# A change to a kernel

A Trainium2 kernel in Tile. Each change is traced through the code before it is run; then its result is given, and at the end why.

## The inputs

From the reference program:

~~~python
D_MODEL = 2048
BATCH = 1
SEQ = 256
DEPTH = 2
HEAD_DIM = 128
ROPE_THETA = 10000.0
NORM_EPS = 1e-6
NEG_INF = -1e30
BIG = 1e9
Q_BLOCK = 128
NSA_HEADS = 4
MLA_HEADS = 6
DIL_HEADS = 6
MIX_WIDTH = (NSA_HEADS + MLA_HEADS + DIL_HEADS) * HEAD_DIM
CMP_LEN = 32
CMP_STRIDE = 16
CMP_HIDDEN = 128
SLC_BLOCK = 64
SLC_TOPK = 16
NSA_WINDOW = 512
Q_LORA = 512
KV_LORA = 512
QK_NOPE = 128
QK_ROPE = 64
V_HEAD = 128
DIL_PATTERNS = ((128, 1), (512, 4), (2048, 16))
MEM_LEN = 256
XATTN_HEADS = 4
XATTN_DIM = XATTN_HEADS * HEAD_DIM
D_FF = 4 * D_MODEL
NSA_Q_W = NSA_HEADS * HEAD_DIM
NSA_KV_W = 6 * HEAD_DIM
NSA_GATE_W = 3 * NSA_HEADS
DIL_W = 3 * DIL_HEADS * HEAD_DIM
IN_SPLITS = (NSA_Q_W, NSA_KV_W, NSA_GATE_W, Q_LORA, KV_LORA, QK_ROPE, DIL_W)
D_IN = NSA_Q_W + NSA_KV_W + NSA_GATE_W + Q_LORA + KV_LORA + QK_ROPE + DIL_W
kernel_name = 'hybrid_nsa_mla_dilated_trunk'
_drawn_inputs = setup_inputs
def setup_inputs(seed: int = 0) -> dict:
    key = jax.random.key(seed)
    keys = list(jax.random.split(key, 32))
    it = iter(keys)
    def w(shape, fan_in):
        return jax.random.normal(next(it), shape, jnp.float32) * fan_in ** -0.5
    def gain(n):
        return 1.0 + 0.05 * jax.random.normal(next(it), (DEPTH, n), jnp.float32)
    x = jax.random.normal(next(it), (BATCH, SEQ, D_MODEL), jnp.float32)
    mem = jax.random.normal(next(it), (BATCH, MEM_LEN, D_MODEL), jnp.float32)
    offset = jax.random.randint(next(it), (BATCH, 1), 0, 4096, dtype=jnp.int32)
    positions = offset + jnp.arange(SEQ, dtype=jnp.int32)[None, :]
    return {
        'x': x,
        'mem': mem,
        'positions': positions,
        'g_mix_pre': gain(D_MODEL),
        'w_in': w((DEPTH, D_MODEL, D_IN), D_MODEL),
        'cmp_pos_emb': w((DEPTH, CMP_LEN, HEAD_DIM), 4),
        'w_cmp_k1': w((DEPTH, CMP_LEN * HEAD_DIM, CMP_HIDDEN), CMP_LEN * HEAD_DIM),
        'w_cmp_k2': w((DEPTH, CMP_HIDDEN, HEAD_DIM), CMP_HIDDEN),
        'w_cmp_v1': w((DEPTH, CMP_LEN * HEAD_DIM, CMP_HIDDEN), CMP_LEN * HEAD_DIM),
        'w_cmp_v2': w((DEPTH, CMP_HIDDEN, HEAD_DIM), CMP_HIDDEN),
        'g_q_lora': gain(Q_LORA),
        'g_kv_lora': gain(KV_LORA),
        'w_uq': w((DEPTH, Q_LORA, MLA_HEADS * (QK_NOPE + QK_ROPE)), Q_LORA),
        'w_ukv': w((DEPTH, KV_LORA, MLA_HEADS * (QK_NOPE + V_HEAD)), KV_LORA),
        'w_out': w((DEPTH, MIX_WIDTH, D_MODEL), MIX_WIDTH),
        'g_mix_post': gain(D_MODEL),
        'g_mem_pre': gain(D_MODEL),
        'g_mem_kv': gain(D_MODEL),
        'w_xq': w((DEPTH, D_MODEL, XATTN_DIM), D_MODEL),
        'w_xkv': w((DEPTH, D_MODEL, 2 * XATTN_DIM), D_MODEL),
        'w_xo': w((DEPTH, XATTN_DIM, D_MODEL), XATTN_DIM),
        'g_mem_post': gain(D_MODEL),
        'g_mlp_pre': gain(D_MODEL),
        'w_up': w((DEPTH, D_MODEL, D_FF), D_MODEL),
        'w_down': w((DEPTH, D_FF, D_MODEL), D_FF),
        'g_mlp_post': gain(D_MODEL),
    }
def setup_inputs(seed=0):
    import zlib
    import numpy as np
    out = dict(_drawn_inputs(seed))
    spreads = {}
    factors = {'g_q_lora': 3.583}
    for name, (base, spread) in spreads.items():
        noise = np.random.default_rng([zlib.crc32(name.encode()), seed]).standard_normal(out[name].shape)
        drawn = base * np.exp(spread * noise) if base else spread * noise
        out[name] = __import__('jax').numpy.asarray(drawn.astype(out[name].dtype))
    for name, factor in factors.items():
        out[name] = (out[name] * factor).astype(out[name].dtype)
    return out
~~~

## The kernel

This version passes the check below. Parts that the changes do not touch are left out, as marked.

~~~python
import heapq
import math
from contextlib import ExitStack
import numpy as np
import concourse.bass as bass
import concourse.tile as tile
from concourse import mybir
from concourse._compat import with_exitstack
from concourse.masks import make_identity
F32 = mybir.dt.float32
F32R = mybir.dt.float32r
I32 = mybir.dt.int32
AF = mybir.ActivationFunctionType
OP = mybir.AluOpType
AX = mybir.AxisListType
D = 2048
S = 256
DEPTH = 2
DFF = 8192
EPS = 1e-6
NEG = -1e30
SC = 128 ** -0.5
SC_MLA = 192 ** -0.5
NCMP = 15
C_Q, C_KV, C_CQ, C_CKV, C_KR, C_DQ, C_DK, C_DV = 0, 512, 1292, 1804, 2316, 2380, 3148, 3916
# ... lines 26 to 33 left out
    def dil(q0, k0):
        d = (q0 + p[:, None]) - (k0 + p[None, :])
        n = (d <= 128).astype(int) + (d % 4 == 0) + (d % 16 == 0)
        ok = (d >= 0) & (n > 0)
        return np.where(ok, np.log(np.maximum(n, 1)) / SC, NEG)
# ... lines 39 to 41 left out
    for tb in range(2):
# ... lines 43 to 48 left out
    def __init__(self, dmas, nk, n, gains, passes):
        self.dmas, self.nk, self.n, self.gains, self.left = dmas, nk, n, gains, passes
        self.h = self.l = self.raw = None
        self.pool = False
        self.done_at = None
class Panel:
    def __init__(self, units, n, kts):
        self.units, self.n, self.kts = units, n, kts
class Part:
    def __init__(self, gen, eng, part):
        self.gen, self.eng, self.part = gen, eng, part
    def __getattr__(self, name):
        f = getattr(self.eng, name)
        def call(*a, **k):
            r = f(*a, **k)
            self.gen.track(self.part, name, a, k)
            return r
        return call
class Core:
    def __init__(self, gen, nc):
        self.tensor = Part(gen, nc.tensor, "pe")
        self.scalar = Part(gen, nc.scalar, "act")
        self.vector = Part(gen, nc.vector, "dve")
        self.gpsimd = Part(gen, nc.gpsimd, "pool")
        self.sync = Part(gen, nc.sync, "dma")
AP = bass.AP
def blocks(ap):
    name = ap.tensor.name
    dims = list(ap.ap)
    o = ap.offset % dims[0][0] if dims[0][0] else ap.offset
    offs = [o]
    for step, num in dims[1:-1]:
        if step >= 64 and num > 1:
            offs = [x + step * i for x in offs for i in range(num)]
        else:
            dims[-1] = (dims[-1][0], dims[-1][1] + step * num // max(dims[-1][0], 1))
    last = (dims[-1][1] - 1) * dims[-1][0] if len(dims) > 1 else 0
    return {(name, b) for x in offs for b in range(x // 128, (x + last) // 128 + 1)}
class Gen:
    WBUF = 8
    RAW = 5
    AHEAD = 7
    LAG = 1.2
    TB = 45
    MARGIN = 0.3
    WARM = 7
    T_MORE = 30.0
    T_TAB = 30.0
    def __init__(self, ctx, tc, io):
        self.tc, self.nc, self.io = tc, Core(self, tc.nc), io
        self.clk = dict(pe=0.0, act=0.0, dve=0.0, pool=0.0, dma=0.0)
        self.rd, self.bank = {}, {}
# ... lines 101 to 103 left out
        self.ready = set()
        self.units = []
        self.nconv = self.ndma = self.ncur = 0
        self.const = ctx.enter_context(tc.tile_pool(name="const", bufs=1))
        self.rawp = ctx.enter_context(tc.tile_pool(name="raw", bufs=self.RAW))
        self.wp = ctx.enter_context(tc.tile_pool(name="w", bufs=self.WBUF))
        self.xp = ctx.enter_context(tc.tile_pool(name="xt", bufs=4))
        self.tp = ctx.enter_context(tc.tile_pool(name="t", bufs=self.TB))
        self.sp = ctx.enter_context(tc.tile_pool(name="s", bufs=40))
        self.pp = ctx.enter_context(tc.tile_pool(name="ps", bufs=8, space=bass.MemoryType.PSUM))
        ctx.enter_context(tc.manual_schedule())
    def tt(self, shape=(512,), dt=F32):
        self.seq += 1
        return self.tp.tile([128] + list(shape), dt, tag="t", name=f"t{self.seq}")
    def st(self, n=16):
        self.seq += 1
        return self.sp.tile([128, 16], F32, tag="s", name=f"s{self.seq}")
    def ps(self):
        self.seq += 1
        return self.pp.tile([128, 512], F32, tag="ps", name=f"p{self.seq}")
    @property
    def t(self):
        return self.clk["pe"]
    @t.setter
    def t(self, v):
        self.clk["pe"] = v
    def ready_at(self, *aps):
        return max((self.rd.get(b, 0.0) for ap in aps for b in blocks(ap)), default=0.0)
    def track(self, part, name, a, k):
# ... lines 133 to 173 left out
        for x in outs:
            for b in blocks(x):
                self.rd[b] = end + lat
    def spawn(self, gen, delay=0.0):
        self.seq += 1
        heapq.heappush(self.heap, (self.t + delay, self.seq, gen))
    def when(self, *aps):
        return max(0.0, self.ready_at(*aps) + self.MARGIN - self.t)
    def run_side(self):
        again = []
        while self.heap and self.heap[0][0] <= self.t:
            _, _, g = heapq.heappop(self.heap)
            try:
                d = next(g)
            except StopIteration:
                continue
            self.seq += 1
            again.append((self.t + d, self.seq, g))
        for a in again:
            heapq.heappush(self.heap, a)
    def tick(self):
        self.pump()
        self.run_side()
    def require(self, flag):
        n = 0
        while flag not in self.ready:
            self.t = max(self.t + 0.02, self.heap[0][0] if self.heap else 0.0)
            self.pump()
            self.run_side()
            n += 1
            assert n < 2000, flag
    def wait(self, *flags):
        while not all(f in self.ready for f in flags):
            yield 0.3
# ... lines 208 to 226 left out
    def load(self, u):
        self.seq += 1
        u.raw = self.rawp.tile([128, 2, 512], F32, tag="raw", name=f"r{self.seq}")
        if self.ndma >= self.RAW:
            self.dep = self.units[self.ndma - self.RAW].conv_at
        for sel, ap in u.dmas:
            self.nc.sync.dma_start(sel(u.raw), ap)
        self.dep = 0.0
    def convert(self, u):
        nc = self.nc
        self.seq += 1
        u.h = self.wp.tile([128, 2, 512], F32R, tag="wh", name=f"h{self.seq}")
        u.l = self.wp.tile([128, 2, 512], F32R, tag="wl", name=f"l{self.seq}")
# ... lines 240 to 259 left out
    def gain_col(self, i):
        return self.gT[:, i:i + 1]
# ... lines 262 to 274 left out
    def feed(self):
        while self.ndma < len(self.units) and self.ndma < self.nconv + self.RAW:
            self.load(self.units[self.ndma])
            self.ndma += 1
    def use(self, u):
        i = self.units.index(u, max(0, self.ncur - 16))
        self.ncur = max(self.ncur, i)
        while u.h is None:
            self.convert(self.units[self.nconv])
            self.nconv += 1
            self.feed()
        return u.h, u.l
    def drop(self, u):
        u.left -= 1
        if u.left == 0:
            u.done_at = self.t
            u.h = u.l = None
    def mm3(self, o, ah, al, bh, bl, first, last):
        mm = self.nc.tensor.matmul
        mm(o, ah, bh, start=first, stop=False, skip_group_check=True)
        mm(o, ah, bl, start=False, stop=False, skip_group_check=True)
        mm(o, al, bh, start=False, stop=last, skip_group_check=True)
    def gemm_a(self, panel, lhs, tbs=(0, 1), banks=None):
        n = panel.n
        if banks is None:
            banks = {tb: self.ps() for tb in tbs}
        total = sum(u.nk for u in panel.units)
        i = 0
        for u in panel.units:
            for tb in tbs:
                lhs(u.kt, tb)
            h, l = self.use(u)
            for k in range(u.nk):
                for tb in tbs:
                    xh, xl = lhs(u.kt + k, tb)
                    self.mm3(banks[tb][:, :n], xh, xl, h[:, k, :n], l[:, k, :n], i == 0, i == total - 1)
                i += 1
                if k == u.nk - 1:
                    self.drop(u)
                self.tick()
        return banks
# ... lines 316 to 336 left out
    def gemm_w(self, panel, nblk, mov, both):
# ... lines 338 to 355 left out
        return banks
    def part_mean(self, ssq, scale):
        nc = self.nc
        nc.vector.tensor_reduce(ssq[:, 4:5], ssq[:, 0:3], axis=AX.X, op=OP.add)
        nc.vector.tensor_scalar(ssq[:, 4:5], ssq[:, 4:5], scale, EPS, op0=OP.mult, op1=OP.add)
# ... lines 361 to 368 left out
        def vyy():
            if eng is None and n == 1:
                e.scalar_tensor_tensor(t, y, v, y, op0=OP.mult, op1=OP.mult)
            else:
                e.tensor_mul(t, y, y)
                e.tensor_mul(t, t, v)
# ... lines 375 to 387 left out
    def mean_eps(self, out, ssq, n):
        nc = self.nc
        if ssq.shape[-1] > 1:
            nc.vector.tensor_reduce(out, ssq, axis=AX.X, op=OP.add)
            nc.vector.tensor_scalar(out, out, 1.0 / n, EPS, op0=OP.mult, op1=OP.add)
        else:
            nc.vector.tensor_scalar(out, ssq, 1.0 / n, EPS, op0=OP.mult, op1=OP.add)
    def square_sum(self, src, out):
        self.nc.scalar.activation(self.junk[:, :src.shape[-1]], src, AF.Square, accum_out=out)
    def setup(self):
        nc, io = self.nc, self.io
        c = self.const
        self.cst = c.tile([128, K_END], F32, name="cst")
        graw, graw3 = self.tt()[:, :128], self.tt()[:, :128]
        graw2 = self.tt()[:, :128]
        self.gT = c.tile([128, 208], F32, name="gT")
        self.junk = c.tile([128, 512], F32, name="junk")
# ... lines 405 to 426 left out
        posi = c.tile([128, 4], I32, name="posi")
# ... lines 428 to 434 left out
        for tb in range(2):
            self.spawn(self.first_x(tb))
        def more():
            yield self.T_MORE
            yield self.when(graw2, graw3)
            b = self.ps()
            nc.tensor.transpose(b[:, 128:224], graw3[0:96, :], self.ident[0:96, 0:96])
            nc.scalar.activation(self.gT[:, 32:128], b[:, 128:224], AF.Copy)
            nc.tensor.transpose(b[:, :80], graw2[0:80, :], self.ident[0:80, 0:80])
            nc.scalar.activation(self.gT[:, 128:208], b[:, :80], AF.Copy)
            yield self.T_TAB
            self.tables()
        self.spawn(more())
    def g_index(self, which, l):
        return {"mix": 0, "mem": 32, "kv": 64, "mlp": 96}[which] + 16 * l
    def g_lora(self, which, l):
        return 128 + 64 + {"q": 0, "kv": 8}[which] + 4 * l
    def pos_emb(self, l):
        return self.gT[:, 128 + 32 * l:128 + 32 * l + 32]
    def tables(self):
        nc, c = self.nc, self.const
        posf = c.tile([128, 4], F32, name="posf")
# ... lines 457 to 460 left out
        W = 192
# ... lines 462 to 489 left out
        self.cos = c.tile([128, 3, 128], F32, name="cosd")
        self.sin = c.tile([128, 3, 128], F32, name="sind")
        self.cos_r = c.tile([128, 2, 64], F32, name="cosr")
        self.sin_r = c.tile([128, 2, 64], F32, name="sinr")
# ... lines 494 to 506 left out
    def new_xt(self):
        self.seq += 1
        self.XT = [self.xp.tile([128, 4, 2, 256], F32R, tag="xt", name=f"xt{self.seq}_{c}") for c in range(4)]
        self.rs = self.st()
        self.ep = self.seq
        return self.XT
    def xlhs(self, ep):
        XT = self.XT
        def f(kt, tb):
            self.require(("x", ep, kt // 4, tb))
            a = slice(tb * 128, tb * 128 + 128)
            return XT[kt // 4][:, kt % 4, 0, a], XT[kt // 4][:, kt % 4, 1, a]
        return f
    def xmov(self):
        XT = self.XT
        return lambda kt: (XT[kt // 4][:, kt % 4, 0, :], XT[kt // 4][:, kt % 4, 1, :])
    def xboth(self):
        XT = self.XT
        return lambda kt: XT[kt // 4][:, kt % 4, :, :]
    def x_transpose(self, XT, tb, c):
        b = self.ps()
        for j in range(4):
            self.nc.tensor.transpose(b[:, j * 128:j * 128 + 128], self.H[tb][c][:, j * 128:j * 128 + 128], self.ident)
        v = b.rearrange("p (k t) -> p k t", k=4)
        a = slice(tb * 128, tb * 128 + 128)
        self.nc.scalar.activation(XT[c][:, :, 0, a], v, AF.Copy)
        def low():
            self.nc.vector.tensor_sub(XT[c][:, :, 1, a], v, XT[c][:, :, 0, a].bitcast(F32))
        return low
    def h_rstd(self, tb, rs, ep):
        q = self.st()
        for c in range(4):
            self.square_sum(self.H[tb][c], q[:, c:c + 1])
        v = self.st()
        self.mean_eps(v[:, 0:1], q[:, 0:4], D)
        self.rsqrt(rs[:, tb:tb + 1], v[:, 0:1], self.nc.gpsimd)
        self.ready.add(("rs", ep, tb))
    def first_x(self, tb):
        XT, rs, ep = self.XT0
        for c in range(4):
            yield self.when(self.H[tb][c])
            low = self.x_transpose(XT, tb, c)
            low()
            self.ready.add(("x", ep, c, tb))
        self.h_rstd(tb, rs, ep)
    def chain(self, tb, yg, ssq, XT, rs, ep, r2=None, late=0.0):
        nc = self.nc
        v, s = self.st(), self.st()
        scale = 1.0 / D if r2 is None else r2[:, 2 + tb:3 + tb]
        nc.vector.scalar_tensor_tensor(v[:, 0:1], ssq[:, 3:4], scale, ssq[:, 4:5], op0=OP.mult, op1=OP.add)
        self.rsqrt(s[:, 0:1], v[:, 0:1], times=None if r2 is None else r2[:, tb:tb + 1])
        def upd(c):
            if c in self.UPD_POOL:
                nc.gpsimd.tensor_scalar(yg[c], yg[c], s[:, 0:1], None, op0=OP.mult)
                nc.gpsimd.tensor_add(self.H[tb][c], self.H[tb][c], yg[c])
                return
            nc.vector.scalar_tensor_tensor(self.H[tb][c], yg[c], s[:, 0:1], self.H[tb][c], op0=OP.mult, op1=OP.add)
# ... lines 564 to 584 left out
    def load_post(self, g, l):
        ts = []
        for c in range(4):
            t = self.tt()
            src = self.io[g][l:l + 1, c * 512:c * 512 + 512]
            self.nc.sync.dma_start(t, bass.AP(tensor=src.tensor, offset=src.offset, ap=[[0, 128], [1, 512]]))
            ts.append(t)
        return ts
    def y_evac(self, bank, g, ssq):
        y = self.tt()
        self.square_sum(bank, ssq)
        self.nc.vector.tensor_mul(y, bank, g)
        return y
    def rope(self, src, cos, sin, n, d, pr=slice(0, 128)):
        nc = self.nc
        hf = d // 2
        a, b = self.tt(), self.tt()
        av = a[:, :n * d].rearrange("p (h d) -> p h d", d=d)[pr]
        bv = b[:, :n * d].rearrange("p (h d) -> p h d", d=d)[pr]
        m = cos.shape[0]
        nc.vector.tensor_mul(av, src, cos[:, None, :].to_broadcast([m, n, d]))
        nc.vector.tensor_mul(bv[:, :, 0:hf], src[:, :, hf:d], sin[:, None, 0:hf].to_broadcast([m, n, hf]))
        nc.vector.tensor_mul(bv[:, :, hf:d], src[:, :, 0:hf], sin[:, None, hf:d].to_broadcast([m, n, hf]))
        nc.vector.tensor_add(av, av, bv)
        return a, av
    def transpose_group(self, srcs, parts=128):
        nc = self.nc
        b = self.ps()
        for j, s in enumerate(srcs):
            nc.tensor.transpose(b[:parts, j * 128:j * 128 + 128], s, self.ident)
        t = self.tt((4, 128))
        n = len(srcs) * 128
        nc.scalar.activation(t.rearrange("p a b -> p (a b)")[:parts, :n], b[:parts, :n], AF.Copy)
        return t
    def scores(self, terms, mask, scale, gate=None):
        nc = self.nc
        b = self.ps()
        for i, (qb, kb) in enumerate(((0, 0), (1, 0), (1, 1))):
            for j, (q, k) in enumerate(terms):
                nc.tensor.matmul(b[:, i * 128:i * 128 + 128], q(qb), k(kb), start=(j == 0), stop=(j == len(terms) - 1))
        e = self.tt()
        m = self.st()
        for qb, (a, z) in enumerate(((0, 128), (128, 384))):
            nc.vector.tensor_tensor_reduce(e[:, a:z], b[:, a:z], mask[:, a:z], op0=OP.add, op1=OP.max, scale=1.0,
                                           scalar=-3e38, accum_out=m[:, qb:qb + 1])
        nc.vector.tensor_scalar(m[:, 2:4], m[:, 0:2], -scale, None, op0=OP.mult)
        for qb, (a, z) in enumerate(((0, 128), (128, 384))):
            nc.scalar.activation(e[:, a:z], e[:, a:z], AF.Exp, scale=scale, bias=m[:, 2 + qb:3 + qb],
                                 accum_out=m[:, 4 + qb:5 + qb])
        nc.vector.reciprocal(m[:, 6:8], m[:, 4:6])
        if gate is not None:
            nc.vector.tensor_mul(m[:, 6:8], m[:, 6:8], gate)
        for qb, (a, z) in enumerate(((0, 128), (128, 384))):
            nc.vector.tensor_scalar(e[:, a:z], e[:, a:z], m[:, 6 + qb:7 + qb], None, op0=OP.mult)
        return e
    def probs_t(self, e):
        nc = self.nc
        b = self.ps()
        for i in range(3):
            nc.tensor.transpose(b[:, i * 128:i * 128 + 128], e[:, i * 128:i * 128 + 128], self.ident)
        p = self.tt()
        nc.scalar.activation(p[:, :384], b[:, :384], AF.Copy)
        return p
    def split_out(self, o, key):
        t = self.tt((2, 256), F32R)
        self.nc.scalar.activation(t[:, 0, :], o, AF.Copy)
        self.nc.vector.tensor_sub(t[:, 1, :], o, t[:, 0, :].bitcast(F32))
        self.OT[key] = t
        self.ready.add(("o", self.layer, key))
    def pv(self, o, p, v, first, last):
        mm = self.nc.tensor.matmul
        mm(o, v(0), p[:, 0:256], start=first, stop=False)
        mm(o[:, 128:256], v(1), p[:, 256:384], start=False, stop=last)
    def head(self, key, terms, v, mask, scale, lane):
        e = self.scores(terms, mask, scale)
        yield self.when(e)
        p = self.probs_t(e)
        yield self.when(p)
        o = self.ps()[:, :256]
        self.pv(o, p, v, True, True)
        self.split_out(o, key)
        yield 0.3
    def lane(self, gens):
        for g in gens:
            yield from g
    def plan_layer(self, l):
        io, P = self.io, {}
        w = io["w_in"][l]
        gm = self.g_index("mix", l)
        pl = lambda c0, n, passes=1: self.plan(w, 0, 16, c0, n, gain=gm, passes=passes)
        P["cq"] = pl(C_CQ, 512, 2 if l else 1)
        P["ckv"] = pl(C_CKV, 512)
        P["krq"] = pl(C_KR, 448)
        if l == 0:
            for m in range(DEPTH):
# ... lines 680 to 683 left out
        def strided(off, width, cnt, step):
            def f(v):
                out = []
                for k in range(2):
                    src = v[:, k, off - off % step:off - off % step + cnt * step] \
                        .rearrange("p (h d) -> p h d", d=step)[:, :, off % step:off % step + width]
                    sel = lambda t, k=k: t[:, k, :cnt * width].rearrange("p (h d) -> p h d", d=width)
                    out.append((sel, src))
                return out
            return f
# ... lines 694 to 697 left out
        for i in range(3):
            P["ukv", i] = self.plan(io["w_ukv"][l], 0, 4, 512 * i, 512, gain=gk)
        P["kc"] = pl(C_KV, 384)
        P["vs"] = pl(C_KV + 384, 396)
        us = []
        for r in range(0, 32, 4):
            d = []
            for j, nm in enumerate(("w_cmp_k1", "w_cmp_v1")):
                src = io[nm][l][r * 128:(r + 4) * 128, :].rearrange("(r p) n -> p r n", p=128)
                d.append((lambda t, j=j: t.rearrange("p a b -> p (a b)").rearrange("p (r j n) -> p r j n", j=2, n=128)[:, :, j, :], src))
            u = Unit(d, 2, 512, None, 1)
            u.kt = r
# ... lines 710 to 736 left out
    UPD_POOL = (3,)
    ON_POOL = (5,)
    XO_POOL = (1, 3, 5)
    def proj_evac(self, bank, n, tb, rs, ep):
        self.require(("rs", ep, tb))
        t = self.tt()
        self.nc.scalar.activation(t[:, :n], bank[:, :n], AF.Copy, scale=rs[:, tb:tb + 1])
        return t
# ... lines 745 to 764 left out
    def split_tiles(self):
        return [[self.tt((2, 256), F32R) for _ in range(2)] for _ in range(2)]
# ... lines 767 to 770 left out
        for tb in range(2):
# ... lines 772 to 774 left out
        for tb in range(2):
# ... lines 776 to 781 left out
        for tb in range(2):
# ... lines 783 to 800 left out
    def cross_kv(self, P):
        nc = self.nc
        self.KV = []
        def mov(kt):
            self.require(("mem", kt // 2))
            h, lo = self.MT[kt // 2]
            return h[:, kt % 2, :], lo[:, kt % 2, :]
        def lhs(kt, tb):
            h, lo = self.MT[kt // 2]
            a = slice(tb * 128, tb * 128 + 128)
            return h[:, kt % 2, a], lo[:, kt % 2, a]
        for m in range(DEPTH):
            banks = self.gemm_b(P["xk", m], 4, mov)
            K = []
# ... lines 815 to 819 left out
            V = []
# ... lines 821 to 826 left out
    def mixer(self, l, P):
        nc = self.nc
        self.layer = l
        ep, rs = self.ep, self.rs
        lhs = self.xlhs(ep)
        self.OT = {}
        caus = self.cst[:, K_CAUS:K_CAUS + 384]
        dilm = self.cst[:, K_DIL:K_DIL + 384]
        L = {}
        cqT = self.split_tiles()
        b = {} if l else self.gemm_a(P["cq"], lhs)
        for tb in range(2):
            if l:
                b = self.gemm_a(P["cq"], lhs, (tb,))
            def cq_task(b=b, tb=tb):
                yield from self.wait(("rs", ep, tb))
                t = self.proj_evac(b[tb], 512, tb, rs, ep)
                yield from self.lora_norm(t, tb, "cq", cqT)
# ... lines 845 to 849 left out
        for tb in range(2):
# ... lines 851 to 853 left out
        krq = [self.proj_evac(b[tb], 448, tb, rs, ep) for tb in range(2)]
        qd0 = {}
        kpe = self.tt((2, 128))
        def krq_task():
            yield from self.wait("tables")
            for tb in range(2):
                a, av = self.rope(krq[tb][:, 64:448].rearrange("p (h d) -> p h d", d=128), self.cos[:, tb, :],
# ... lines 861 to 874 left out
        def low_lhs(T, name):
            def f(kt, tb):
                self.require((name, l, tb))
                a = slice(tb * 128, tb * 128 + 128)
                return T[0][kt // 2][:, kt % 2, a], T[1][kt // 2][:, kt % 2, a]
            return f
        def low_mov(T, name):
            def f(kt):
                self.require((name, l, 0))
                self.require((name, l, 1))
                return T[0][kt // 2][:, kt % 2, :], T[1][kt // 2][:, kt % 2, :]
            return f
        b = self.gemm_a(P["uqp"], low_lhs(cqT, "cq"))
        qpe = {}
        qp_raw = []
        for tb in range(2):
# ... lines 891 to 893 left out
        def qpe_task():
            yield from self.wait("tables")
            for tb in range(2):
                a, av = self.rope(qp_raw[tb][:, :384].rearrange("p (h d) -> p h d", d=64), self.cos_r[:, tb, :],
                                  self.sin_r[:, tb, :], 6, 64)
                yield self.when(a)
                qpe[tb] = self.transpose_group([a[:, j * 128:j * 128 + 128] for j in range(3)])
                yield 0.3
            self.ready.add(("qpe", l))
        self.spawn(qpe_task())
        qn, kn, vm = [], [], []
        def pair_evac(b, n):
            t = self.tt((2, 256))
            nc.scalar.activation(t.rearrange("p a b -> p (a b)")[:, :n], b[:, :n], AF.Copy)
            return t
        for i in range(2):
            b = self.gemm_b(P["uqn%d" % i], 3, low_mov(cqT, "cq"))
            qn.append(pair_evac(b[0], 512))
            qn.append(pair_evac(b[1], 256))
        qn_of = {0: (0, 0), 1: (0, 1), 2: (1, 0), 3: (2, 0), 4: (2, 1), 5: (3, 0)}
        cqT = None
        mv, lh = low_mov(ckT, "ckv"), low_lhs(ckT, "ckv")
        for i in range(3):
            pn = P["ukv", i]
            bk, bv = self.ps(), self.ps()
            for u in pn.units:
                h, lo = self.use(u)
                for k in range(2):
# ... lines 922 to 924 left out
                    for j in range(2):
                        o = bk[:, j * 256:j * 256 + 256]
                        c = slice(j * 256, j * 256 + 128)
                        nc.tensor.matmul(o, h[:, k, c], xh, start=f and j == 0, stop=False, skip_group_check=True)
                        nc.tensor.matmul(o, h[:, k, c], xl, start=False, stop=False, skip_group_check=True)
                        nc.tensor.matmul(o, lo[:, k, c], xh, start=False, stop=z and j == 1, skip_group_check=True)
                    for tb in range(2):
                        sh, sl = lh(kt, tb)
                        hv = h[:, k, :].rearrange("p (j e d) -> p j e d", j=2, e=2)[:, :, 1, :]
                        lv = lo[:, k, :].rearrange("p (j e d) -> p j e d", j=2, e=2)[:, :, 1, :]
                        o = bv[:, tb * 256:tb * 256 + 256].rearrange("p (j d) -> p j d", j=2)
                        self.mm3(o, sh, sl, hv, lv, f and tb == 0, z and tb == 1)
                    if k == 1:
                        self.drop(u)
                    self.tick()
            kn.append(pair_evac(bk, 512))
            vm.append(pair_evac(bv, 512))
            self.ready.add(("ukv", l, i))
        ckT = None
        def mla_head(hd):
            yield from self.wait(("ukv", l, hd // 2), ("qpe", l), ("krq", l))
            qt, qi = qn_of[hd]
            yield self.when(qn[qt], kn[hd // 2], qpe[0], qpe[1], kpe)
            hf = 64 * (hd % 2)
            tn = (lambda tb: qn[qt][:, qi, tb * 128:tb * 128 + 128],
                  lambda kb: kn[hd // 2][:, hd % 2, kb * 128:kb * 128 + 128])
            tp = (lambda tb: qpe[tb][hf:hf + 64, hd // 2, :], lambda kb: kpe[hf:hf + 64, kb, :])
            v = lambda kb: vm[hd // 2][:, kb, (hd % 2) * 128:(hd % 2) * 128 + 128]
            yield from self.head(4 + hd, [tn, tp], v, caus, SC_MLA, 0)
        self.spawn(self.lane([mla_head(h) for h in (0, 2, 4)]))
        self.spawn(self.lane([mla_head(h) for h in (1, 3, 5)]), 2.0)
        b = self.gemm_a(P["kc"], lhs)
        kc = [self.proj_evac(b[tb], 384, tb, rs, ep) for tb in range(2)]
        X = {}
        def cmp_task():
            yield self.when(*kc)
            bt = self.ps()
            for e in range(2):
                for tb in range(2):
                    nc.tensor.transpose(bt[:, e * 256 + tb * 128:e * 256 + tb * 128 + 128],
                                        kc[tb][:, e * 128:e * 128 + 128], self.ident)
            pe = self.pos_emb(l)
            for hf in range(2):
                x = self.tt((16, 32))
                if hf:
                    nc.vector.memset(x.rearrange("p r (e c) -> p r e c", e=2)[:, :, :, 15:16], 0.0)
                n = 15 if hf else 16
                for e in range(2):
                    src = bt[:, e * 256:e * 256 + 256].rearrange("p (c r) -> p r c", r=16)[:, :, hf:hf + n]
                    nc.vector.tensor_add(x[:, :, e * 16:e * 16 + n], src,
                                         pe[:, hf * 16:hf * 16 + 16][:, :, None].to_broadcast([128, 16, n]))
                xh, xl = self.tt((16, 32), F32R), self.tt((16, 32), F32R)
                nc.scalar.activation(xh, x, AF.Copy)
                nc.vector.tensor_sub(xl, x, xh.bitcast(F32))
                X[hf] = (xh, xl)
                yield 1.0
            self.ready.add(("cmpx", l))
        self.spawn(cmp_task())
        kT = {}
        b = self.gemm_a(P["vs"], lhs)
        vs = [self.proj_evac(b[tb], 396, tb, rs, ep) for tb in range(2)]
        gates = self.st()
        gates2 = self.st()
        gt = [gates, gates2]
        v_sw = vs
        def ks_task():
            yield from self.wait("tables")
            for tb in range(2):
                g = gt[tb][:, 0:12]
                nc.scalar.activation(g, vs[tb][:, 384:396], AF.Exp, scale=-1.0)
                nc.vector.tensor_scalar(g, g, 1.0, None, op0=OP.add)
                nc.vector.reciprocal(g, g)
# ... lines 997 to 1017 left out
        X = None
# ... lines 1019 to 1021 left out
        cm = {}
        def cmp2():
# ... lines 1024 to 1047 left out
            nc.scalar.activation(kk[0:15, 0:128], bk[0:15, 0:128], AF.Copy)
            yield from self.wait("tables")
            a, av = self.rope(kk[0:15, 0:128].rearrange("p (h d) -> p h d", d=128), self.cos[0:15, 2, :],
                              self.sin[0:15, 2, :], 1, 128, slice(0, 15))
# ... lines 1052 to 1060 left out
        nqT = {}
        pc = {}
        def nq_task():
            for tb in range(2):
                a, av = self.rope(nq[tb].rearrange("p (h d) -> p h d", d=128), self.cos[:, tb, :],
                                  self.sin[:, tb, :], 4, 128)
                yield self.when(a)
                nqT[tb] = self.transpose_group([a[:, j * 128:j * 128 + 128] for j in range(4)])
                yield 0.3
            self.ready.add(("nqT", l))
            yield from self.wait(("cmp", l))
            yield self.when(nqT[0], nqT[1], cm["k"], cm["v"])
            bs = self.ps()
            for tb in range(2):
                for j in range(4):
                    o = (tb * 4 + j) * 16
                    nc.tensor.matmul(bs[:, o:o + 15], nqT[tb][:, j, :], cm["k"], start=True, stop=True)
            e = self.tt((2, 256))
            ev = e[:, 0, 0:128].rearrange("p (g c) -> p g c", c=16)[:, :, 0:15]
            e4 = e[:, 0, 0:128].rearrange("p (t h c) -> p t h c", t=2, c=16)[:, :, :, 0:15]
            sv = bs[:, 0:128].rearrange("p (t h c) -> p t h c", t=2, c=16)[:, :, :, 0:15]
            pp = self.tt((2, 256))
            nc.vector.memset(pp[:, 0, :], 0.0)
            pv4 = pp[:, 0, :].rearrange("p (t h c) -> p t h c", t=2, c=32)[:, :, :, 0:15]
            pv3 = pp[:, 0, :].rearrange("p (g c) -> p g c", c=32)[:, :, 0:15]
            madd = self.cst[:, K_CADD:K_CADD + 32].rearrange("p (t c) -> p t c", t=2)[:, :, 0:15]
            m01 = self.cst[:, K_C01:K_C01 + 32].rearrange("p (t c) -> p t c", t=2)[:, :, 0:15]
            m = self.st()
            m2 = self.st()
            for tb in range(2):
                nc.vector.tensor_add(e4[:, tb], sv[:, tb], madd[:, tb, None, :].to_broadcast([128, 4, 15]))
            nc.vector.tensor_reduce(m[:, 0:8], ev, axis=AX.X, op=OP.max)
            nc.vector.tensor_sub(ev, ev, m[:, 0:8][:, :, None].to_broadcast([128, 8, 15]))
            nc.scalar.activation(ev, ev, AF.Exp, scale=SC)
            nc.vector.tensor_reduce(m[:, 8:16], ev, axis=AX.X, op=OP.add)
            nc.vector.reciprocal(m2[:, 0:8], m[:, 8:16])
            for tb in range(2):
                nc.vector.tensor_mul(m2[:, 4 * tb:4 * tb + 4], m2[:, 4 * tb:4 * tb + 4],
                                     gt[tb][:, 0:12].rearrange("p (h g) -> p h g", g=3)[:, :, 0])
                nc.vector.tensor_mul(e4[:, tb], e4[:, tb], m01[:, tb, None, :].to_broadcast([128, 4, 15]))
            nc.vector.tensor_mul(pv3, ev, m2[:, 0:8][:, :, None].to_broadcast([128, 8, 15]))
            yield self.when(pp)
            bt = self.ps()
            for tb in range(2):
                nc.tensor.transpose(bt[:, tb * 128:tb * 128 + 128], pp[:, 0, tb * 128:tb * 128 + 128], self.ident)
            nc.scalar.activation(pp[:, 1, :], bt[:, 0:256], AF.Copy)
            pc["t"] = pp[:, 1, :]
            self.ready.add(("pc", l))
        self.spawn(nq_task())
        def nsa_head(hd):
            yield from self.wait(("nqT", l), ("kT", l))
            gb = self.st()
            yield self.when(*[t[b] for t in (nqT, kT) for b in range(2)])
            for br in range(2):
                for tb in range(2):
                    nc.vector.tensor_copy(gb[:, 2 * br + tb:2 * br + tb + 1], gt[tb][:, 3 * hd + 1 + br:3 * hd + 2 + br])
            q = lambda tb: nqT[tb][:, hd, :]
            es = []
            for br in range(2):
                es.append(self.scores([(q, lambda kb, br=br: kT[kb][:, br, :])], caus, SC, gate=gb[:, 2 * br:2 * br + 2]))
                yield 1.0
            ps_ = []
            for br in range(2):
                yield self.when(es[br])
                ps_.append(self.probs_t(es[br]))
            yield from self.wait(("pc", l))
            yield self.when(ps_[0], ps_[1], pc["t"])
            o = self.ps()[:, :256]
            self.pv(o, ps_[0], lambda kb: vs[kb][:, 0:128], True, False)
            self.pv(o, ps_[1], lambda kb: vs[kb][:, 256:384], False, False)
            nc.tensor.matmul(o, cm["v"][32 * hd:32 * hd + 15, :], pc["t"][32 * hd:32 * hd + 15, :], start=False, stop=True)
            self.split_out(o, hd)
            yield 0.3
        self.spawn(self.lane([nsa_head(h) for h in (0, 2)]))
        self.spawn(self.lane([nsa_head(h) for h in (1, 3)]), 2.5)
        def rot_task(raw, out, flag):
            for tb in range(2):
                a, av = self.rope(raw[tb][:, :384].rearrange("p (h d) -> p h d", d=128), self.cos[:, tb, :],
                                  self.sin[:, tb, :], 3, 128)
                yield self.when(a)
                out[tb] = self.transpose_group([a[:, j * 128:j * 128 + 128] for j in range(3)])
                yield 0.3
            self.ready.add(flag)
        def dil_head(g, j, qT, kTd, v):
            yield from self.wait(("dq", l, g), ("dk", l, g), ("dv", l, g))
            yield self.when(*[t[b] for t in (qT, kTd, v) for b in range(2)])
            yield from self.head(10 + 3 * g + j, [(lambda tb: qT[tb][:, j, :], lambda kb: kTd[kb][:, j, :])],
                                 lambda kb: v[kb][:, j * 128:j * 128 + 128], dilm, SC, 0)
        qT = qd0
        self.ready.add(("dq", l, 0))
        for g in range(2):
            kTd, v = {}, {}
            if g:
                qT = {}
                b = self.gemm_a(P["dq1"], lhs)
                raw = [self.proj_evac(b[tb], 384, tb, rs, ep) for tb in range(2)]
                self.spawn(rot_task(raw, qT, ("dq", l, 1)))
            b = self.gemm_a(P["dk%d" % g], lhs)
            raw = [self.proj_evac(b[tb], 384, tb, rs, ep) for tb in range(2)]
            self.spawn(rot_task(raw, kTd, ("dk", l, g)))
            b = self.gemm_a(P["dv%d" % g], lhs)
            for tb in range(2):
                v[tb] = self.proj_evac(b[tb], 384, tb, rs, ep)
            self.ready.add(("dv", l, g))
            self.spawn(self.lane([dil_head(g, j, qT, kTd, v) for j in (0, 2)]))
            self.spawn(self.lane([dil_head(g, 1, qT, kTd, v)]), 2.0)
        raw = kTd = v = qT = None
        post = self.load_post("g_mix_post", l)
        def olhs(kt, tb):
            self.require(("o", l, kt))
            t = self.OT[kt]
            a = slice(tb * 128, tb * 128 + 128)
            return t[:, 0, a], t[:, 1, a]
        self.out_proj([P["wo", p] for p in range(4)], olhs, post)
        self.OT = None
    def out_proj(self, panels, lhs, post):
        ssq = [self.st(), self.st()]
        yg = [[None] * 4, [None] * 4]
        for p in range(3):
            b = self.gemm_a(panels[p], lhs)
            for tb in range(2):
                yg[tb][p] = self.y_evac(b[tb], post[p], ssq[tb][:, p:p + 1])
        XT = self.new_xt()
        for tb in range(2):
            self.part_mean(ssq[tb], 1.0 / D)
        for tb in range(2):
            b = self.gemm_a(panels[3], lhs, (tb,))
            yg[tb][3] = self.y_evac(b[tb], post[3], ssq[tb][:, 3:4])
            self.spawn(self.chain(tb, yg[tb], ssq[tb], XT, self.rs, self.ep))
            self.run_side()
    def xattn(self, l, P):
        nc = self.nc
        self.layer = l
        ep, rs = self.ep, self.rs
        lhs = self.xlhs(ep)
        K, V = self.KV[l]
        OH = [[self.tt((4, 128), F32R) for _ in range(2)] for _ in range(2)]
        def att(tb, bank):
            q = self.tt()
            nc.scalar.activation(q, bank, AF.Copy)
            yield self.when(q)
            qT = self.transpose_group([q[:, j * 128:j * 128 + 128] for j in range(4)])
            yield from self.wait(("rs", ep, tb))
            yield self.when(qT)
            sr = self.st()
            nc.vector.tensor_scalar(sr[:, 0:1], rs[:, tb:tb + 1], SC, None, op0=OP.mult)
            E, B = [], []
            m = self.st()
            for pr in range(2):
                b = self.ps()
                for j in range(2):
                    nc.tensor.matmul(b[:, j * 256:j * 256 + 256], qT[:, 2 * pr + j, :],
                                     K[pr][:, j, :], start=True, stop=True)
                B.append(b)
            for pr in range(2):
                a = slice(2 * pr, 2 * pr + 2)
# ... lines 1217 to 1231 left out
            PT = []
# ... lines 1233 to 1252 left out
        for tb in range(2):
# ... lines 1254 to 1257 left out
        XT = self.new_xt()
        for tb in range(2):
# ... lines 1260 to 1270 left out
    def mlp(self, l, P, last):
        nc = self.nc
        ep, rs = self.ep, self.rs
        lhs, mov, both = self.xlhs(ep), self.xmov(), self.xboth()
        y = [[None] * 4, [None] * 4]
        ssq = [self.st(), self.st()]
        def relu2(banks, pair):
            r = self.tt((2, 256))
            for j in range(2):
                nc.scalar.activation(r[:, j, :], banks[j][:, 256:512], AF.Copy)
            for j in range(2):
                nc.vector.tensor_add(r[:, j, :], banks[j][:, 0:256], r[:, j, :])
            nc.vector.scalar_tensor_tensor(r, r, 0.0, r, op0=OP.max, op1=OP.mult)
            h, lo = pair
            nc.scalar.activation(h, r, AF.Copy)
            nc.vector.tensor_sub(lo, r, h.bitcast(F32))
# ... lines 1287 to 1302 left out
        for q in range(4):
# ... lines 1304 to 1316 left out
            if q == 3:
                post = self.load_post("g_mlp_post", l)
                XT = None if last else self.new_xt()
# ... lines 1320 to 1323 left out
            def hlhs(kt, tb):
                if q == 0:
                    self.require(("up0", l, tb))
                h, lo = hid[kt // 2]
                a = slice(tb * 128, tb * 128 + 128)
                return h[:, kt % 2, a], lo[:, kt % 2, a]
            def evac(tb, p, bank):
                if q == 0:
                    y[tb][p] = self.tt()
                    nc.scalar.activation(y[tb][p], bank, AF.Copy)
                else:
                    nc.vector.tensor_add(y[tb][p], y[tb][p], bank)
                if q == 3:
                    self.square_sum(y[tb][p], ssq[tb][:, p:p + 1])
                    yg = self.tt()
                    nc.vector.tensor_mul(yg, y[tb][p], post[p])
                    y[tb][p] = yg
# ... lines 1341 to 1353 left out
    def run(self):
# ... lines 1355 to 1357 left out
        XT = self.new_xt()
# ... lines 1359 to 1370 left out
def trunk_kernel(ctx: ExitStack, tc: tile.TileContext, io):
    Gen(ctx, tc, io).run()
_INS = ["x", "mem", "positions", "g_mix_pre", "w_in", "cmp_pos_emb", "w_cmp_k1", "w_cmp_k2", "w_cmp_v1", "w_cmp_v2",
        "g_q_lora", "g_kv_lora", "w_uq", "w_ukv", "w_out", "g_mix_post", "g_mem_pre", "g_mem_kv", "w_xq", "w_xkv",
        "w_xo", "g_mem_post", "g_mlp_pre", "w_up", "w_down", "g_mlp_post"]
_OUTS = [((1, S, D), "float32")]
def kernel(**inputs):
# ... lines 1378 to 1383 left out
    for name, a in data.items():
        arrays[f"in_{name}_dram"] = a
        io[name] = nc.dram_tensor(f"in_{name}_dram", a.shape, mybir.dt.from_np(a.dtype), kind="ExternalInput").ap()
    for i, (shape, dtype) in enumerate(_OUTS):
        io["out"] = nc.dram_tensor(f"out_{i}_dram", shape, mybir.dt.from_np(np.dtype(dtype)), kind="ExternalOutput").ap()
# ... lines 1389 to 1393 left out
~~~

## The check

Each version is built for the chip and then run in the instruction-level simulator with its race detector on. The run must end, and the outputs must be finite and agree with the reference within bounds. A version can fail by a data race, a semaphore race, a deadlock, NaN or inf, wrong values, a read of memory that it has not written, or a refusal by the build. The simulator fills memory that was never written with NaN and refuses most reads of bytes that still belong to an earlier tile. Tile gives a tile its slot at its first write; tiles of one tag take their slots in the order in which the code first writes them, while other ready work may be reordered; a deadlock over slots is found when the kernel is built.

## Change 1, to the kernel above

~~~diff
--- before.py
+++ after.py
@@ -645,24 +645,34 @@
         p = self.tt()
         nc.scalar.activation(p[:, :384], b[:, :384], AF.Copy)
         return p
-    def split_out(self, o, key):
-        t = self.tt((2, 256), F32R)
-        self.nc.scalar.activation(t[:, 0, :], o, AF.Copy)
-        self.nc.vector.tensor_sub(t[:, 1, :], o, t[:, 0, :].bitcast(F32))
-        self.OT[key] = t
-        self.ready.add(("o", self.layer, key))
+    def split_out(self, o, keys):
+        n = len(keys)
+        if n == 1:
+            t = self.tt((2, 256), F32R)
+            th, tl = t[:, 0:1, :], t[:, 1:2, :]
+        else:
+            th, tl = self.tt((2, 256), F32R), self.tt((2, 256), F32R)
+        v = o[:, 0:256 * n].rearrange("p (a b) -> p a b", b=256)
+        self.nc.scalar.activation(th, v, AF.Copy)
+        self.nc.vector.tensor_sub(tl, v, th.bitcast(F32))
+        for j, key in enumerate(keys):
+            self.OT[key] = (th[:, j, :], tl[:, j, :])
+            self.ready.add(("o", self.layer, key))
     def pv(self, o, p, v, first, last):
         mm = self.nc.tensor.matmul
         mm(o, v(0), p[:, 0:256], start=first, stop=False)
         mm(o[:, 128:256], v(1), p[:, 256:384], start=False, stop=last)
-    def head(self, key, terms, v, mask, scale, lane):
-        e = self.scores(terms, mask, scale)
-        yield self.when(e)
-        p = self.probs_t(e)
-        yield self.when(p)
-        o = self.ps()[:, :256]
-        self.pv(o, p, v, True, True)
-        self.split_out(o, key)
+    def heads(self, hs, mask, scale):
+        es = [self.scores(terms, mask, scale) for _, terms, _ in hs]
+        yield self.when(*es)
+        ps = [self.probs_t(e) for e in es]
+        yield self.when(*ps)
+        for i in range(0, len(hs), 2):
+            o = self.ps()
+            two = hs[i:i + 2]
+            for j, (_, _, v) in enumerate(two):
+                self.pv(o[:, 256 * j:256 * j + 256], ps[i + j], v, True, True)
+            self.split_out(o, [key for key, _, _ in two])
         yield 0.3
     def lane(self, gens):
         for g in gens:
@@ -941,18 +951,18 @@
             vm.append(pair_evac(bv, 512))
             self.ready.add(("ukv", l, i))
         ckT = None
-        def mla_head(hd):
-            yield from self.wait(("ukv", l, hd // 2), ("qpe", l), ("krq", l))
-            qt, qi = qn_of[hd]
-            yield self.when(qn[qt], kn[hd // 2], qpe[0], qpe[1], kpe)
-            hf = 64 * (hd % 2)
-            tn = (lambda tb: qn[qt][:, qi, tb * 128:tb * 128 + 128],
-                  lambda kb: kn[hd // 2][:, hd % 2, kb * 128:kb * 128 + 128])
-            tp = (lambda tb: qpe[tb][hf:hf + 64, hd // 2, :], lambda kb: kpe[hf:hf + 64, kb, :])
-            v = lambda kb: vm[hd // 2][:, kb, (hd % 2) * 128:(hd % 2) * 128 + 128]
-            yield from self.head(4 + hd, [tn, tp], v, caus, SC_MLA, 0)
-        self.spawn(self.lane([mla_head(h) for h in (0, 2, 4)]))
-        self.spawn(self.lane([mla_head(h) for h in (1, 3, 5)]), 2.0)
+        def mla_heads(i):
+            yield from self.wait(("ukv", l, i), ("qpe", l), ("krq", l))
+            yield self.when(*[qn[qn_of[2 * i + e][0]] for e in range(2)], kn[i], qpe[0], qpe[1], kpe)
+            def one(e):
+                hd = 2 * i + e
+                qt, qi = qn_of[hd]
+                hf = 64 * e
+                tn = (lambda tb: qn[qt][:, qi, tb * 128:tb * 128 + 128], lambda kb: kn[i][:, e, kb * 128:kb * 128 + 128])
+                tp = (lambda tb: qpe[tb][hf:hf + 64, i, :], lambda kb: kpe[hf:hf + 64, kb, :])
+                return 4 + hd, [tn, tp], lambda kb: vm[i][:, kb, e * 128:e * 128 + 128]
+            yield from self.heads([one(0), one(1)], caus, SC_MLA)
+        self.spawn(self.lane([mla_heads(i) for i in range(3)]))
         b = self.gemm_a(P["kc"], lhs)
         kc = [self.proj_evac(b[tb], 384, tb, rs, ep) for tb in range(2)]
         X = {}
@@ -1107,32 +1117,34 @@
             pc["t"] = pp[:, 1, :]
             self.ready.add(("pc", l))
         self.spawn(nq_task())
-        def nsa_head(hd):
+        def nsa_heads(hds):
             yield from self.wait(("nqT", l), ("kT", l))
-            gb = self.st()
+            gb = {hd: self.st() for hd in hds}
             yield self.when(*[t[b] for t in (nqT, kT) for b in range(2)])
-            for br in range(2):
-                for tb in range(2):
-                    nc.vector.tensor_copy(gb[:, 2 * br + tb:2 * br + tb + 1], gt[tb][:, 3 * hd + 1 + br:3 * hd + 2 + br])
-            q = lambda tb: nqT[tb][:, hd, :]
-            es = []
-            for br in range(2):
-                es.append(self.scores([(q, lambda kb, br=br: kT[kb][:, br, :])], caus, SC, gate=gb[:, 2 * br:2 * br + 2]))
-                yield 1.0
-            ps_ = []
-            for br in range(2):
-                yield self.when(es[br])
-                ps_.append(self.probs_t(es[br]))
+            for hd in hds:
+                for br in range(2):
+                    for tb in range(2):
+                        nc.vector.tensor_copy(gb[hd][:, 2 * br + tb:2 * br + tb + 1],
+                                              gt[tb][:, 3 * hd + 1 + br:3 * hd + 2 + br])
+            def score(br):
+                return [self.scores([(lambda tb, hd=hd: nqT[tb][:, hd, :], lambda kb: kT[kb][:, br, :])], caus, SC,
+                                    gate=gb[hd][:, 2 * br:2 * br + 2]) for hd in hds]
+            e0 = score(0)
+            yield self.when(*e0)
+            p0 = [self.probs_t(e) for e in e0]
+            e1 = score(1)
+            yield self.when(*e1)
+            p1 = [self.probs_t(e) for e in e1]
             yield from self.wait(("pc", l))
-            yield self.when(ps_[0], ps_[1], pc["t"])
-            o = self.ps()[:, :256]
-            self.pv(o, ps_[0], lambda kb: vs[kb][:, 0:128], True, False)
-            self.pv(o, ps_[1], lambda kb: vs[kb][:, 256:384], False, False)
-            nc.tensor.matmul(o, cm["v"][32 * hd:32 * hd + 15, :], pc["t"][32 * hd:32 * hd + 15, :], start=False, stop=True)
-            self.split_out(o, hd)
+            yield self.when(*p0, *p1, pc["t"])
+            for j, hd in enumerate(hds):
+                o = self.ps()[:, :256]
+                self.pv(o, p0[j], lambda kb: vs[kb][:, 0:128], True, False)
+                self.pv(o, p1[j], lambda kb: vs[kb][:, 256:384], False, False)
+                nc.tensor.matmul(o, cm["v"][32 * hd:32 * hd + 15, :], pc["t"][32 * hd:32 * hd + 15, :], start=False, stop=True)
+                self.split_out(o, [hd])
             yield 0.3
-        self.spawn(self.lane([nsa_head(h) for h in (0, 2)]))
-        self.spawn(self.lane([nsa_head(h) for h in (1, 3)]), 2.5)
+        self.spawn(self.lane([nsa_heads((0, 1)), nsa_heads((2, 3))]))
         def rot_task(raw, out, flag):
             for tb in range(2):
                 a, av = self.rope(raw[tb][:, :384].rearrange("p (h d) -> p h d", d=128), self.cos[:, tb, :],
@@ -1141,11 +1153,13 @@
                 out[tb] = self.transpose_group([a[:, j * 128:j * 128 + 128] for j in range(3)])
                 yield 0.3
             self.ready.add(flag)
-        def dil_head(g, j, qT, kTd, v):
+        def dil_heads(g, qT, kTd, v):
             yield from self.wait(("dq", l, g), ("dk", l, g), ("dv", l, g))
             yield self.when(*[t[b] for t in (qT, kTd, v) for b in range(2)])
-            yield from self.head(10 + 3 * g + j, [(lambda tb: qT[tb][:, j, :], lambda kb: kTd[kb][:, j, :])],
-                                 lambda kb: v[kb][:, j * 128:j * 128 + 128], dilm, SC, 0)
+            def one(j):
+                return (10 + 3 * g + j, [(lambda tb: qT[tb][:, j, :], lambda kb: kTd[kb][:, j, :])],
+                        lambda kb: v[kb][:, j * 128:j * 128 + 128])
+            yield from self.heads([one(j) for j in range(3)], dilm, SC)
         qT = qd0
         self.ready.add(("dq", l, 0))
         for g in range(2):
@@ -1162,15 +1176,14 @@
             for tb in range(2):
                 v[tb] = self.proj_evac(b[tb], 384, tb, rs, ep)
             self.ready.add(("dv", l, g))
-            self.spawn(self.lane([dil_head(g, j, qT, kTd, v) for j in (0, 2)]))
-            self.spawn(self.lane([dil_head(g, 1, qT, kTd, v)]), 2.0)
+            self.spawn(dil_heads(g, qT, kTd, v))
         raw = kTd = v = qT = None
         post = self.load_post("g_mix_post", l)
         def olhs(kt, tb):
             self.require(("o", l, kt))
-            t = self.OT[kt]
+            th, tl = self.OT[kt]
             a = slice(tb * 128, tb * 128 + 128)
-            return t[:, 0, a], t[:, 1, a]
+            return th[:, a], tl[:, a]
         self.out_proj([P["wo", p] for p in range(4)], olhs, post)
         self.OT = None
     def out_proj(self, panels, lhs, post):
~~~

### Trace

**Step 1. The hunks.**
- `split_out(o, keys)`: n heads in one evacuation. For n = 1 it takes one `t` tile with `th, tl = t[:, 0:1, :], t[:, 1:2, :]`. For n = 2 it takes two tiles of `(2, 256)` F32R. `self.OT[key]` becomes a pair of APs.
- `heads(hs, mask, scale)`: all scores, then all `probs_t`, then PV for two heads in one PSUM bank, columns 0:256 and 256:512.
- `mla_heads(i)`: heads 2i and 2i+1 together, with one lane instead of two.
- `nsa_heads(hds)`: pairs (0,1) and (2,3), one lane, with branch 0 before branch 1.
- `dil_heads(g, ...)`: three heads at once.
- `olhs` unpacks `th, tl`.

**Step 2. Two PV groups in one bank.** Both start with `mm(o, v(0), p[:, 0:256], start=first, stop=False)`, so does the second start lose the first head?
- Head j=0: the start clears the bank's bits, writes 0:256 and sets those bits. `mm(o[:, 128:256], ...)` then adds on 128:256. The head is complete.
- Head j=1: the start clears every bit of the bank, but not the data (the Trainium skill's PSUM page). It writes 256:512, and the second matmul adds on 384:512, whose bits were just set.
- No later matmul adds to 0:256.

The groups are sequential in TensorE's in-order matmul stream, so the clearing does no harm. The values are right.

**Step 3. Group bookkeeping.** The stop names only columns 128:256, and `pv` passes no `skip_group_check`. Could a group check see 0:128 as open when head 1 starts? Before the change such a bank was read over 0:256 after the same stop, so a partial stop followed by a read was already accepted. A second start in the same tile after a partial stop is new. `scores` makes several starts in one bank, but each of its groups stops over its full range. The Trainium skill does not say how the tool tracks this, and the hardware result is correct. This remains a small refusal risk.

**Step 4. Shapes in `split_out`.**
- n = 2: `o[:, 0:512]` becomes [128, 2, 256]. `th` and `tl` are [128, 2, 256], 2048 bytes each, the size of a `t` slot. `th.bitcast(F32)` on a tile is the form of `xh.bitcast(F32)`.
- n = 1: `v` is [128, 1, 256] and `t[:, 0:1, :]` is [128, 1, 256]. The subtract writes `t[:, 1:2, :]`, disjoint from its input.
- For NSA, `o` is `self.ps()[:, :256]`, and `o[:, 0:256]` stays inside it.
- For the third dilated head, i = 2 and `two` has one entry. Only 0:256 is written and only 0:256 is read, so no unwritten PSUM is touched.

The subtract has one PSUM input, `v`, and its output is F32R in SBUF. ScalarE also reads PSUM. Both operands are legal.

**Step 5. OT consumers.** `th[:, j, :]` is [128, 256], and `olhs` slices `[:, a]` to [128, 128]. Keys: NSA 0..3; MLA 4+2i and 5+2i give 4..9; dilated 10+3g+j gives 10..15. All 16 are added to `ready`, and `require(("o", l, kt))` precedes each lookup. The part of `blocks()` shown folds a size-1 dim of step 256 into the last one and over-covers; that adds keys to the timing model only and omits no written block. `track` is partly left out.

**Step 6. Late binding.**
- MLA: `one(e)` has its own `qt, qi, hf`. For i=1, e=1, hd=3 gives `qn_of[3] = (2, 0)`, with `kn[1][:, 1, ...]`, `qpe[tb][64:128, 1, :]` and `vm[1][:, kb, 128:256]`, the former indices. `kn[i]` is read after the wait on `("ukv", l, i)`.
- NSA: `hd=hd` is bound as a default and `br` is a parameter. PV lambdas are consumed at once.
- Dilated: `g, qT, kTd, v` are arguments, so the later `raw = kTd = v = qT = None` does not reach them. In `heads`, local `ps` does not hide `self.ps`.

**Step 7. NSA data.** `gb[hd]` columns 0..3 are written by four copies before `score(0)` reads 0:2 and `score(1)` reads 2:4. `gt` is written in `ks_task` (partly left out), still behind `("kT", l)`. The accumulation per head starts once and stops at the compressed matmul, after `("pc", l)`, in a bank of its own.

**Step 8. PSUM slots.** Does asking for three score banks while `gemm_a` holds two hang? Each `scores` call emits all readers of its bank before the next `self.ps()`; `probs_t` and the PV/`split_out` pair do likewise. No bank in the new code crosses a yield. A later bank waits only on instructions already emitted, so those lines close this.

**Step 9. `t` slots (45).** A tile holds its slot until its last access has finished.
- OT cost: an MLA pair uses 2 tiles as before. A dilated group uses 2 + 1 = 3 as before.
- Transients: MLA had one `e`/`p` per lane over two lanes; now 2 `e`, then 2 more `p` are emitted, and the `e` tiles have no readers left. The dilated set holds 3 across each yield where two lanes held 2.
- NSA: the former two lanes held 2 × 2 `e`, then 4 `p`. Now 2 `e0`, then 2 `p0` + 2 `e1`, then 4 `p`: at most 4 across a yield.

So the growth is about one tile per dilated group, plus longer lives for inputs from using one lane. At the last dilated panels the holders include `vs`, `kT`, `nqT`, `pp`, two dilated sets and finished OT; four `post` follow. The exact total cannot be formed, because `cross_kv`, `cmp2`, `ks_task` and `pump` are partly left out. Between the NSA spawn and `load_post` stand five panels (dk0, dv0, dq1, dk1, dv1), which gives the two NSA pairs room to drain, and MLA starts several panels earlier. Overflow is possible, not shown.

**Step 10. `s` slots (40).** Each score set emits its uses of `m` at once. Only two `gb` per pair live across yields, where two lanes held two. The count is unchanged.

**Step 11. Progress.** Does a single lane starve `require`? The loop moves `self.t` to the next heap time, and every waiting generator yields 0.3. `("pc", l)` comes from `nq_task`, which does not depend on the heads. No flag cycle appears.

**Step 12. Weighing.** No race or wrong value follows from the printed lines. Tile still orders bank and tile accesses. The riskiest new access is the second PV group's start in a bank holding a finished head; it is closed because the start clears bits, not data, and nothing accumulates on 0:256 afterwards. The remaining risks are slot exhaustion in tag `t`, then a group check in the tool. The forecast is a pass.

Verdict before the run: it passes the check (chance of passing: 75 in 100).

### Result

The version passed the check. It also gave the right result on a Trainium2 chip.

## Why change 1 passed

A near version failed with a data race:

~~~text
PsumBankConflict: PSUM bank conflict (core 0): PE WRITE(p664_3789) and the earlier PE WRITE(p664_3789) both use PSUM bank 2, partitions 0-31, and nothing orders them: the earlier instruction is PE instruction #1904 and engine PE is only synchronized with PE instructions through #1872. PSUM collision: two Tensor Engine matmuls from different row tiles (stationary operands at SBUF partitions 0 and 32, tiling mode 32x128) write the same PSUM bank quadrant (partitions 0-127 and 0-127) without ordering. The PE array runs different row tiles of one tiling mode concurrently; on trn2 this is NRT error 1004 (PSUM_COLLISION) at 4 or more fp32 columns per matmul and silently wrong sums at 1-2 columns.
[cut]
~~~

From that version to this one:

~~~diff
--- before.py
+++ after.py
@@ -1138,11 +1138,10 @@
             yield from self.wait(("pc", l))
             yield self.when(*p0, *p1, pc["t"])
-            o = self.ps()
             for j, hd in enumerate(hds):
-                oj = o[:, 256 * j:256 * j + 256]
-                self.pv(oj, p0[j], lambda kb: vs[kb][:, 0:128], True, False)
-                self.pv(oj, p1[j], lambda kb: vs[kb][:, 256:384], False, False)
-                nc.tensor.matmul(oj, cm["v"][32 * hd:32 * hd + 15, :], pc["t"][32 * hd:32 * hd + 15, :], start=False, stop=True)
-            self.split_out(o, hds)
+                o = self.ps()[:, :256]
+                self.pv(o, p0[j], lambda kb: vs[kb][:, 0:128], True, False)
+                self.pv(o, p1[j], lambda kb: vs[kb][:, 256:384], False, False)
+                nc.tensor.matmul(o, cm["v"][32 * hd:32 * hd + 15, :], pc["t"][32 * hd:32 * hd + 15, :], start=False, stop=True)
+                self.split_out(o, [hd])
             yield 0.3
         self.spawn(self.lane([nsa_heads((0, 1)), nsa_heads((2, 3))]))
~~~

The riskiest place is the compressed-branch matmul, whose stationary operand is `cm["v"][32 * hd:32 * hd + 15, :]`. It has 15 rows starting at partition 32·hd, so heads 0 and 1 use row tiles 0 and 32, and heads 2 and 3 use 64 and 96.

The near version took one `o = self.ps()` before the loop and put both heads in its column halves. The message reports two PE writes to one bank from "stationary operands at SBUF partitions 0 and 32, tiling mode 32x128". That is likely the pair for heads 0 and 1. Disjoint columns do not help.

The passing version runs `o = self.ps()[:, :256]` inside the loop, so each head's row tile writes its own live PSUM tile.

The shared banks in `heads` stay safe because `pv` takes all 128 partitions of `v(0)` and `v(1)`. Both heads then use the full-array row position and keep matmul order. The MLA rope operands do start at partition 0 or 64 (`hf`), but each `scores` call takes its own bank.

The deciding rule is in the message and in the Trainium skill's PSUM page: different row tiles may not write one bank and quadrant at the same time.

The trace in hindsight. The forecast was right. Step 2 decided the shared bank in `heads`: the second start clears bits, not data, and nothing adds to columns 0:256 afterwards. Step 7 noted that each NSA head has "a bank of its own", but did not connect this with the row tiles at 32·hd.

Step 12 is false in "Tile still orders bank and tile accesses": two TensorE writes to one tile get queue order only, which is not enough across row tiles of one tiling mode that write the same bank quadrant. Here the separate banks give the protection.

The result settles the group-check doubt of step 3 and the slot doubt of step 9, whose total rested on left-out lines. The five panels and the at most 4 NSA tiles across a yield recount correctly.

To carry over. When matmuls of several heads are merged into one PSUM bank, compare the start partition and row count of each stationary operand. Operands in different row tiles of one tiling mode that write the same bank quadrant need separate banks, or ordering between them, even when their output columns are disjoint.
